# A change to a kernel

A Trainium2 kernel in Tile. Each change is traced through the code before it is run; then its result is given, and at the end why.

## The inputs

From the reference program:

~~~python
D_MODEL = 1024
BATCH = 1
SEQ = 256
DEPTH = 2
GRID_W = 64
MEM_LEN = 256
HEAD_DIM = 64
DA_HEADS = 4
DA_VDIM = 2 * HEAD_DIM
DA_QK = DA_HEADS * 2 * HEAD_DIM
DA_V = DA_HEADS * DA_VDIM
Q_BLOCK = 128
NA_HEADS = 8
NA_W = NA_HEADS * HEAD_DIM
NA_WIN_ROWS = 8
NA_WIN_COLS = 16
NA_QCOLS = 16
NA_KCOLS = 32
SC_W = 512
SC_K = 3
N_BRANCH = 3
BRANCH_W = 512
IN_SPLITS = (DA_QK, DA_QK, DA_V, NA_W, NA_W, NA_W, SC_W, SC_W, SC_W, N_BRANCH * D_MODEL)
IN_COLS = 7680
XA_HEADS = 4
XA_DIM = D_MODEL // XA_HEADS
D_FF = 2816
FFN_K = 3
ROPE_THETA = 10000.0
LN_EPS = 1e-5
D_MIX = D_MODEL
POOL_WIDTH = D_MIX // 4
POOL_WINDOWS = (2, 4, 8, 16)
POOL_GROUP = POOL_WIDTH // len(POOL_WINDOWS)
MOBA_WIDTH = D_MIX // 4
MOBA_HEADS = MOBA_WIDTH // HEAD_DIM
MOBA_BLOCK = 256
MOBA_TOPK = 3
MOBA_QCHUNK = 32
DIL_WIDTH = D_MIX // 4
DIL_HEADS = DIL_WIDTH // HEAD_DIM
DILATIONS = ((128, 1), (512, 4), (2048, 16))
CONV_WIDTH = D_MIX - POOL_WIDTH - MOBA_WIDTH - DIL_WIDTH
CONV_KERNEL = 31
def setup_inputs(seed=0):
    out = dict(first_inputs(seed))
    for name, value in second_inputs(seed + 1).items():
        if name != "x":
            out[name + "_2"] = value
    return out
def setup_inputs(seed=0):
    import zlib
    import numpy as np
    out = dict(_drawn_inputs(seed))
    spreads = {}
    factors = {'lam_q1': 6.622,
     'lam_q2': 4.96,
     'lam_k2': 7.276,
     'subln_g': 24.818,
     'rpb': 38.629,
     'ffn_conv_b': 8.0,
     'conv_b_2': 6.724,
     'conv_ln_b_2': 8.0}
    for name, (base, spread) in spreads.items():
        noise = np.random.default_rng([zlib.crc32(name.encode()), seed]).standard_normal(out[name].shape)
        drawn = base * np.exp(spread * noise) if base else spread * noise
        out[name] = __import__('jax').numpy.asarray(drawn.astype(out[name].dtype))
    for name, factor in factors.items():
        out[name] = (out[name] * factor).astype(out[name].dtype)
    return out
~~~

## The kernel

This version passes the check below. Parts that the changes do not touch are left out, as marked.

~~~python
import math
from contextlib import ExitStack
import numpy as np
import concourse.bass as bass
import concourse.tile as tile
from concourse import mybir
from concourse.masks import make_identity
from concourse._compat import with_exitstack
F32 = mybir.dt.float32
F32R = mybir.dt.float32r
I32 = mybir.dt.int32
AF = mybir.ActivationFunctionType
# ... lines 13 to 17 left out
DFF = 2816
NFF = DFF // 128
# ... lines 20 to 79 left out
def pack_weights(I):
# ... lines 81 to 98 left out
    def cols(w, c0, nk=8):
        return w[:, c0:c0 + 128].reshape(nk, 128, 128).transpose(1, 0, 2)
    out = np.empty((len(ORDER), 128, 2048), np.float32)
    for i, e in enumerate(ORDER):
# ... lines 103 to 109 left out
        elif kind == "UG":
# ... lines 111 to 115 left out
            else:
                a, ao = I["ffn%s_up_2" % n[1]][l], 0
                g, go = I["ffn%s_gate_2" % n[1]][l], 0
            b = np.stack([cols(a, ao + j * 128), cols(g, go + j * 128)], 1)
        elif kind == "B":
# ... lines 121 to 124 left out
            elif n in ("f1", "f2"):
                m = np.concatenate([I["ffn%s_up_2" % n[1]][l][:, :256], I["ffn%s_gate_2" % n[1]][l][:, :256]], 1)
# ... lines 127 to 131 left out
        elif kind == "BK":
            w, _ = sel(n, l)
# ... lines 134 to 138 left out
C_FF, C_SC, C_CV, C_CB, C_PS, C_PW, N_COLS = 0, 176, 200, 324, 328, 332, 588
def pack_cols(I):
    c = np.zeros((128, N_COLS), np.float32)
    for l in range(DEPTH):
        f = np.concatenate([I["ffn_conv_w"][l], I["ffn_conv_b"][l][None]], 0)
        c[:, C_FF + 88 * l:C_FF + 88 * l + 88] = f.reshape(4, NFF, 128).transpose(2, 1, 0).reshape(128, 88)
# ... lines 145 to 147 left out
        c[:, C_PS + 2 * l:C_PS + 2 * l + 2] = I["pool_scale_2"][l].reshape(2, 128).T
# ... lines 149 to 156 left out
def constants():
# ... lines 158 to 160 left out
    rope = np.stack([np.cos(ang), np.sin(ang)], 1).reshape(2, 128, 2, 32).transpose(1, 0, 2, 3)
# ... lines 162 to 166 left out
    c1 = np.concatenate([rope.reshape(128, 128), namask, np.broadcast_to(inv2, (128, 8))], 1).astype(np.float32)
    d = t[:, None] - t[None, :]
    cm = np.where(d >= 0, 0.0, NEG)
    mult = ((d >= 0) & (d <= 128)).astype(int) + ((d >= 0) & (d % 4 == 0)) + ((d >= 0) & (d % 16 == 0))
# ... lines 171 to 177 left out
    return c1, c2, c3
class Gen:
    def __init__(self, nc, tc, T, ctx):
        self.nc, self.tc, self.T, self.ctx = nc, tc, T, ctx
        P = lambda name, bufs, **k: ctx.enter_context(tc.tile_pool(name=name, bufs=bufs, **k))
        self.p_stg = P("stg", 5)
        self.p_hl = P("hl", NHL)
        self.p_one = P("one", 1)
        self.p_xT = P("xT", 1)
        self.p_ring = P("ring", 23)
        self.p_tmp = P("tmp", 8)
        self.p_sm = P("sm", 24)
        PS = bass.MemoryType.PSUM
        self.p_acc = P("acc", 4, space=PS)
        self.p_sc = P("sc", 2, space=PS)
        self.p_tp = P("tp", 2, space=PS)
        self.n = 0
        self.cur = 0
        self.n_dma = 0
        self.n_split = 0
        self.stg = {}
        self.hl = {}
        self.lead = 5
# ... lines 201 to 206 stand in the diff
    def tmp(self, shape, dt=F32):
        return self.p_tmp.tile(shape, dt, tag="tmp", name=self.nm("tmp"))
    def ring(self, shape, dt=F32):
        return self.p_ring.tile(shape, dt, tag="ring", name=self.nm("ring"))
    def pair(self):
        return self.ring([128, 2, 256], F32R)
    def sm(self, n):
        t = self.p_sm.tile([128, 8], F32, tag="sm", name=self.nm("sm"))
        return t[:, :n]
    def acc(self):
        return self.p_acc.tile([128, 512], F32, tag="acc", name=self.nm("acc"))
    def sc(self):
        return self.p_sc.tile([128, 512], F32, tag="sc", name=self.nm("sc"))
    def tp(self):
        return self.p_tp.tile([128, 512], F32, tag="tp", name=self.nm("tp"))
    def dma_w(self):
        i = self.n_dma
        if i >= 2 * len(ORDER):
            return
        t = self.p_stg.tile([128, 1024], F32, tag="stg", name=self.nm("stg"))
        self.nc.sync.dma_start(t, self.T["wpack"][i // 2, :, (i % 2) * 1024:(i % 2) * 1024 + 1024])
        self.stg[i] = t
        self.n_dma += 1
    def split_w(self):
        i = self.n_split
        s = self.stg.pop(i)
        h = self.p_hl.tile([128, 1024], F32R, tag="wh", name=self.nm("wh"))
        l = self.p_hl.tile([128, 1024], F32R, tag="wl", name=self.nm("wl"))
        self.nc.scalar.copy(h, s)
# ... lines 236 to 239 left out
    def pump(self, upto):
        if self.floor is not None:
            upto = min(upto, self.floor + NHL - 1)
        while self.n_split <= min(upto, 2 * len(ORDER) - 1):
# ... lines 244 to 248 left out
    def take(self, key, part):
        assert ORDER[self.cur // 2] == key and self.cur % 2 == part, (ORDER[self.cur // 2], key, part)
        self.pump(self.cur + self.lead)
        r = self.hl.pop(self.cur)
        self.cur += 1
# ... lines 254 to 270 stand in the diff
    def mm3(self, out, lh, ll, rh, rl, start, stop):
        mm = self.nc.tensor.matmul
        mm(out, lh, rh, start=start, stop=False)
        mm(out, lh, rl, start=False, stop=False)
        mm(out, ll, rh, start=False, stop=stop)
    def half_A(self, key, part, out, x, nk=8):
        h, l = self.take(key, part)
        for s in range(8 // nk):
            for k in range(nk):
                c = (s * nk + k) * 128
                xp = x(k)
                self.mm3(out[:, s, :] if nk < 8 else out, h[:, c:c + 128], l[:, c:c + 128], xp[:, 0, :], xp[:, 1, :],
                         k == 0, k == nk - 1)
    def chunk_A(self, key, x, step=True, pool=None):
        ps = (pool or self.acc)()
        p3 = ps.rearrange("p (a b) -> p a b", a=2)
        for s in range(2):
            self.half_A(key, s, p3[:, s, :], x)
            if step:
                self.step()
        return p3
    def group_B(self, keys, x, step=True, ncol=512):
        ps = [self.acc() for _ in range(2)]
        nh = 1024 // ncol
        i, n = 0, len(keys) * 2 * nh
        for key in keys:
            for part in range(2):
                h, l = self.take(key, part)
                for kk in range(nh):
                    xp = x(i)
                    w = slice(kk * ncol, kk * ncol + ncol)
                    for t in range(2):
                        ts = slice(t * 128, t * 128 + 128)
                        o = ps[t][:, :ncol]
                        mm = self.nc.tensor.matmul
                        mm(o, xp[:, 0, ts], h[:, w], start=(i == 0), stop=False)
                        mm(o, xp[:, 0, ts], l[:, w], start=False, stop=False)
                        mm(o, xp[:, 1, ts], h[:, w], start=False, stop=(i == n - 1))
                    i += 1
                if step is True or step == (key[-1], part):
                    self.step()
        return ps
    def group_Bt(self, keys, x, between):
        ps = [self.acc() for _ in range(2)]
        self.hold()
        w = []
        for key in keys:
            for part in range(2):
                h, l = self.take(key, part)
                w.extend((h[:, c:c + 512], l[:, c:c + 512]) for c in (0, 512))
        mm = self.nc.tensor.matmul
        for t in range(2):
            ts = slice(t * 128, t * 128 + 128)
            for i, (h, l) in enumerate(w):
                mm(ps[t], x(i)[:, 0, ts], h, start=(i == 0), stop=False)
                mm(ps[t], x(i)[:, 0, ts], l, start=False, stop=False)
            for i, (h, l) in enumerate(w):
                mm(ps[t], x(i)[:, 1, ts], h, start=False, stop=(i == 7))
# ... lines 329 to 332 left out
    def run_BK(self, keys, x, after_t0, mid=None):
        b = [[self.acc() for _ in range(2)] for _ in range(2)]
        n = 2 * len(keys)
        held = []
        mm = self.nc.tensor.matmul
        def one(t, c, h, l, i):
            xp = x(i)
            ts = slice(t * 128, t * 128 + 128)
            w = slice(c * 512, c * 512 + 512)
            o = b[t][c]
            mm(o, xp[:, 0, ts], h[:, w], start=(i == 0), stop=False)
# ... lines 344 to 365 left out
    def split_to(self, dst_h, dst_l, src, scale=None):
        nc = self.nc
        if scale is None:
            nc.scalar.copy(dst_h, src)
            nc.vector.tensor_sub(dst_l, src, dst_h.bitcast(F32))
        else:
            nc.scalar.activation(dst_h, src, AF.Copy, scale=scale)
            nc.vector.scalar_tensor_tensor(dst_l, src, scale, dst_h.bitcast(F32), op0=ALU.mult, op1=ALU.subtract)
# ... lines 374 to 380 left out
    def rstd(self, v, eps, scale=1.0):
# ... lines 382 to 384 left out
        nc.vector.tensor_scalar(a, v, scale, eps, op0=ALU.mult, op1=ALU.add)
# ... lines 386 to 390 left out
    def ln_chain(self, xs, sums, g, b):
        nc = self.nc
        nm, ns, ss, a = self.sm(1), self.sm(1), self.sm(2), self.sm(1)
        nc.vector.tensor_scalar(ns, sums[:, 0:1], sums[:, 1:2], -1.0 / 32768.0, op0=ALU.add, op1=ALU.mult)
        nc.vector.tensor_scalar(nm, sums[:, 0:1], sums[:, 1:2], -1.0 / 1024.0, op0=ALU.add, op1=ALU.mult)
        for c in range(2):
            q = self.tmp([128, 512])
            nc.scalar.activation(q, xs[c], AF.Square, bias=ns, scale=1.0 / 32.0, accum_out=ss[:, c:c + 1])
        for c in range(2):
            nc.vector.scalar_tensor_tensor(xs[c], xs[c], nm, g[c], op0=ALU.add, op1=ALU.mult)
        nc.vector.tensor_scalar(a, ss[:, 0:1], ss[:, 1:2], LN_EPS, op0=ALU.add, op1=ALU.add)
        r = self.power(a)
        for c in range(2):
            nc.vector.scalar_tensor_tensor(xs[c], xs[c], r, b[c], op0=ALU.mult, op1=ALU.add)
        return xs
    def rms_chain(self, xs, g):
        nc = self.nc
        ss, a = self.sm(2), self.sm(1)
        out = [self.tmp([128, 512]) for _ in range(2)]
        for c in range(2):
            nc.scalar.activation(out[c], xs[c], AF.Square, scale=1.0 / 32.0, accum_out=ss[:, c:c + 1])
        nc.vector.tensor_scalar(a, ss[:, 0:1], ss[:, 1:2], RMS_EPS, op0=ALU.add, op1=ALU.add)
# ... lines 413 to 416 left out
    def transpose_in(self, t, halves, xT):
        nc = self.nc
        for c in range(2):
            p = self.tp()
            for j in range(4):
                nc.tensor.transpose(p[:, j * 128:j * 128 + 128], halves[c][:, j * 128:j * 128 + 128], self.ident)
            p3 = p.rearrange("p (a b) -> p a b", a=4)
            ts = slice(t * 128, t * 128 + 128)
            self.split_to(xT[:, 4 * c:4 * c + 4, 0, ts], xT[:, 4 * c:4 * c + 4, 1, ts], p3)
    def new_xT(self):
        return self.p_xT.tile([128, 8, 2, 256], F32R, tag="xT", name=self.nm("xT"))
# ... lines 428 to 444 left out
    def comb_ln(self, v, ps, s):
        self.nc.vector.scalar_tensor_tensor(v, v, ALPHA, ps, op0=ALU.mult, op1=ALU.add, accum_out=s)
# ... lines 447 to 449 left out
    def rms_end(self, keys, x, scale, gap, final=False):
        nc = self.nc
        g = self.bcast_rows(gap, D)
        def comb(v, ps, s=None):
            nc.vector.scalar_tensor_tensor(v, ps, scale, v, op0=ALU.mult, op1=ALU.add)
# ... lines 455 to 460 left out
            for c in range(2):
                nc.sync.dma_start(self.T["out"][0, t * 128:t * 128 + 128, c * 512:c * 512 + 512], out[c])
        finish(1, self.run_BK(keys, x, lambda banks: finish(0, banks)))
        return None, None
# ... lines 465 to 471 stand in the diff
                yield
                continue
# ... lines 474 to 499 stand in the diff
                nc.vector.reciprocal(rd, d["den"])
# ... lines 501 to 506 stand in the diff
                if d["nk"][0] == 256:
                    nc.scalar.copy(PT, d["tp"])
                else:
                    nc.scalar.copy(PT[:, 0], d["tp"][:, 0])
                    nc.scalar.copy(PT[:, 1, 1], d["tp"][:, 1, 1])
                d["PT"] = PT
            if line[1]:
                d = line[1]
                nk = d["nk"]
                sc3 = d["sc"].rearrange("p (a b) -> p a b", a=2)
                mx, nmx, den = self.sm(2), self.sm(2), self.sm(2)
                Pt = self.tmp([128, 2, 256])
# ... lines 519 to 521 left out
                else:
                    src = Pt
                    for m in range(2):
                        nc.vector.tensor_tensor_reduce(out=Pt[:, m, :nk[m]], in0=sc3[:, m, :nk[m]], in1=d["bias"](m), op0=ALU.add,
                                                       op1=ALU.max, scale=1.0, scalar=-3e38, accum_out=mx[:, m:m + 1])
                nc.vector.tensor_scalar(nmx, mx, -1.0, None, op0=ALU.mult)
                for m in range(2):
# ... lines 529 to 534 stand in the diff
    def norm_plain(self, Pt, rd, nk):
        for m in range(2):
            self.nc.vector.tensor_scalar(Pt[:, m, :nk[m]], Pt[:, m, :nk[m]], rd[:, m:m + 1], None, op0=ALU.mult)
        return Pt
    def heads_unit(self, qT, kT, v, i, bias, nk, dst, vc, done=None):
        nc = self.nc
        r = slice(64 * i, 64 * i + 64)
        def A(sc):
            for t in range(2):
                nc.tensor.matmul(sc[:, t, :nk[t]], qT[r, t * 128:t * 128 + 128], kT[r, :nk[t]], start=True, stop=True)
        def C(PT, o):
            full = nk[0] == 256
            vs = slice(vc + 64 * i, vc + 64 * i + 64)
            nc.tensor.matmul(o[r, :256], v[0][:, vs], PT[:, 0, :, :].rearrange("p a b -> p (a b)"), start=True, stop=False)
            if full:
                nc.tensor.matmul(o[r, :256], v[1][:, vs], PT[:, 1, :, :].rearrange("p a b -> p (a b)"), start=False, stop=True)
            else:
                nc.tensor.matmul(o[r, 128:256], v[1][:, vs], PT[:, 1, 1, :], start=False, stop=True)
        def post(o):
            self.split_to(dst[r, 0, :], dst[r, 1, :], o[r, :256])
            if done:
                done()
        return dict(A=A, C=C, post=post, nk=nk, bias=bias, norm=self.norm_plain)
    def setup(self):
# ... lines 559 to 561 left out
        self.ident = one.tile([128, 128], F32, name="ident")
        self.mhalf = one.tile([128, 8], F32, name="mhalf")
        self.cols = one.tile([128, N_COLS], F32, name="cols")
# ... lines 565 to 567 left out
        self.c1 = one.tile([128, 200], F32, name="c1")
    def first(self, ctx):
# ... lines 570 to 574 left out
        mraw = [self.ring([128, 2, 256]) for _ in range(4)]
# ... lines 576 to 583 left out
        for _ in range(3):
# ... lines 585 to 587 left out
        make_identity(nc, self.ident)
        nc.gpsimd.dma_start(self.c1, T["c1"])
        nc.gpsimd.dma_start(self.cols, T["cols"])
# ... lines 591 to 598 left out
        for k in range(4):
            self.split_to(memT[:, 2 * k:2 * k + 2, 0, :], memT[:, 2 * k:2 * k + 2, 1, :], mraw[k])
            if k < 2:
                self.pump(k)
        def emb(t):
            sums = self.sm(2)
            for c in range(2):
                nc.vector.tensor_scalar(self.halves(t)[c], self.halves(t)[c], 1.0, 0.0, op0=ALU.mult, op1=ALU.add,
# ... lines 607 to 617 left out
        for l in range(DEPTH):
            xT, tr1 = self.mixer1(l, xT, tr1, pna)
            xT, tr1 = self.cross(l, xT, tr1)
            if l == 0:
                self.sides.append(self.small_setup2())
            xT, tr1 = self.ffn1(l, xT, tr1)
        return xT, tr1
    def small_setup(self, lamr):
        nc = self.nc
        for l in range(DEPTH):
            e = []
            for i in range(2):
                pr = self.tmp([128, 64])
# ... lines 631 to 634 left out
                e.append(x)
            nc.vector.scalar_tensor_tensor(self.lam[:, l:l + 1], e[0], LAM_INIT[l], e[1], op0=ALU.add, op1=ALU.subtract)
            nc.vector.tensor_scalar(self.subg[:, l, :], self.subg[:, l, :], 1.0 - LAM_INIT[l], None, op0=ALU.mult)
    def small_setup2(self):
# ... lines 639 to 642 left out
        inv = self.c1[:, 192:200]
# ... lines 644 to 647 left out
        for b in (9, 21, 33):
            c = math.floor(rest * 2.0 ** b) / 2.0 ** b
            parts.append(c)
            rest -= c
        parts.append(rest)
        M = 12582912.0
        r = ang
        for rnd in range(2):
# ... lines 656 to 658 left out
            nc.vector.tensor_scalar(kh, r, 1.0 / (two_pi * 4096.0), M, op0=ALU.mult, op1=ALU.add)
            nc.vector.tensor_scalar(kh, kh, M, 4096.0, op0=ALU.subtract, op1=ALU.mult)
            nc.vector.tensor_scalar(k, r, 1.0 / two_pi, None, op0=ALU.mult)
            nc.vector.tensor_sub(kl, k, kh)
            nc.vector.tensor_scalar(kl, kl, M, None, op0=ALU.add)
            nc.vector.tensor_scalar(kl, kl, M, None, op0=ALU.subtract)
            yield
            for c in parts:
                yield
                for q in (kh, kl):
                    nc.vector.scalar_tensor_tensor(r, q, -c, r, op0=ALU.mult, op1=ALU.add)
        yield
# ... lines 671 to 674 left out
        for j in range(2):
            nc.scalar.activation(self.cs2[:, :, 0, 8 * j:8 * j + 8], self.trig[:, 1], AF.Sin, bias=hp, scale=-1.0)
        nc.scalar.activation(self.cs2[:, :, 1, 0:8], r, AF.Sin, scale=-1.0)
        nc.scalar.activation(self.cs2[:, :, 1, 8:16], r, AF.Sin)
    def xk(self, l, cs, done=None):
        for c in cs:
            ps = self.chunk_A(("A", "xa_k", l, c), lambda k: self.memT[:, k, :, :])
            self.nc.scalar.copy(self.KT[:, 2 * c:2 * c + 2, :], ps)
            if done is not None:
                self.defer(1, lambda c=c: done.append(c))
    def xv(self, l, g, step=True):
        ps = self.group_B([("B", "xa_v", l, g, i) for i in range(2)], lambda k: self.memT[:, k, :, :], step)
        r = []
        for t in range(2):
            v = self.ring([128, 512])
            self.nc.scalar.copy(v, ps[t])
            r.append(v)
        return r
# ... lines 693 to 709 stand in the diff
        ps = self.group_Bt([("B", "vb", l, 0, i) for i in range(2)], x, tr1)
        vb = [self.ring([128, 512]) for _ in range(2)]
        nc.scalar.copy(vb[0], ps[0])
        nc.vector.tensor_copy(vb[1], ps[1])
        qbT, kbT = [], []
        for n, lst, scale in (("qb", qbT, 0.125), ("kb", kbT, 1.0)):
            for c in range(2):
                ps = self.chunk_A(("A", n, l, c), x)
                t = self.ring([128, 2, 256])
                nc.scalar.activation(t, ps, AF.Copy, scale=scale)
                lst.append(t)
        if l == 0:
            self.small_setup(self.lamr)
        yb = [self.pair() for _ in range(4)]
        units = []
        na_m = self.c1[:, 128:192]
        bias = {}
        def na_bias(hp):
            if hp not in bias:
                b = pna.tile([128, 2, 384], F32, tag="nab", name=self.nm("nab"))
                nc.gpsimd.dma_start(b, T["rpb"][l, hp])
                b4 = b.rearrange("p h (r c) -> p (h r) c", c=64)
                nc.gpsimd.tensor_tensor(b4, b4, na_m[:, None, :].to_broadcast([128, 12, 64]), op=ALU.add)
# ... lines 733 to 736 left out
        for hp in range(4):
            for i in range(2):
                units.append(self.heads_unit(qbT[hp // 2][:, hp % 2, :], kbT[hp // 2][:, hp % 2, :], vb, i, na(hp, i),
                                             [256, 256], yb[hp], 128 * hp))
        qkaT = [[], []]
# ... lines 742 to 748 stand in the diff
            def A(sc):
                q, k = qkaT[0][h // 2], qkaT[1][h // 2]
                for t in range(2):
                    nc.tensor.matmul(sc[:, t, :], q[r, h % 2, t * 128:t * 128 + 128], k[r, h % 2, :], start=True, stop=True)
            def norm(Pt, rd, nk):
                if m == 0:
                    first[h] = self.norm_plain(Pt, rd, nk)
                    return None
                r2 = self.sm(2)
                nc.vector.tensor_scalar(r2, rd, self.lam[:, l:l + 1], -1.0, op0=ALU.mult, op1=ALU.mult)
                w = first[h]
                for t in range(2):
                    nc.vector.scalar_tensor_tensor(w[:, t, :], Pt[:, t, :], r2[:, t:t + 1], w[:, t, :], op0=ALU.mult, op1=ALU.add)
                return w
            def C(PT, o):
                for t in range(2):
                    for c in range(2):
                        nc.tensor.matmul(o[:, t * 128:t * 128 + 128], PT[:, c, t, :], va[c][:, h * 128:h * 128 + 128],
                                         start=(c == 0), stop=(c == 1))
            def post(o):
                y = self.tmp([128, 2, 128])
                ya_nat[h] = y
                nc.scalar.copy(y, o[:, :256].rearrange("p (a b) -> p a b", a=2))
                ss = self.sm(2)
                for t in range(2):
                    sq = self.tmp([128, 128])
                    nc.scalar.activation(sq, y[:, t, :], AF.Square, accum_out=ss[:, t:t + 1])
                rr = self.rstd(ss, LN_EPS, 1.0 / 128)
                for t in range(2):
                    nc.vector.scalar_tensor_tensor(y[:, t, :], y[:, t, :], rr[:, t:t + 1], self.subg[:, l, :], op0=ALU.mult, op1=ALU.mult)
            def post2():
# ... lines 780 to 791 stand in the diff
                units.append(diff_unit(h, m))
        side = self.attend(units)
        self.sides.append(side)
# ... lines 795 to 815 stand in the diff
        nc.vector.tensor_copy(va[1], ps[1])
        yc = []
        for c in range(2):
            ps = self.chunk_A(("A", "gc", l, c), x)
            gc = self.tmp([128, 2, 256])
            nc.scalar.copy(gc, ps)
            ps = self.chunk_A(("A", "hc", l, c), x)
            nc.vector.tensor_tensor(gc, ps, gc, op=ALU.mult)
            y = self.tmp([128, 2, 256])
            for s in range(2):
                w = lambda j: self.cols[:, C_SC + 12 * l + 3 * (2 * c + s) + j:C_SC + 12 * l + 3 * (2 * c + s) + j + 1]
                nc.scalar.activation(y[:, s, :], gc[:, s, :], AF.Copy, scale=w(1))
                nc.vector.scalar_tensor_tensor(y[:, s, 1:], gc[:, s, :255], w(0), y[:, s, 1:], op0=ALU.mult, op1=ALU.add)
                nc.vector.scalar_tensor_tensor(y[:, s, :255], gc[:, s, 1:], w(2), y[:, s, :255], op0=ALU.mult, op1=ALU.add)
            ps = self.chunk_A(("A", "gb", l, c), x)
            nc.vector.tensor_tensor(y, ps, y, op=ALU.mult)
            for s in range(2):
# ... lines 833 to 842 stand in the diff
                for j in range(2):
                    ps = self.chunk_A(("A", "gate%d" % i, l, 2 * c + j), x)
                    g = self.tmp([128, 2, 256])
                    nc.scalar.activation(g, ps, AF.Sigmoid)
# ... lines 847 to 853 stand in the diff
                        macc[m] = self.ring([128, 2, 256])
                        nc.vector.tensor_tensor(macc[m], ps, gs[j], op=ALU.mult)
                    else:
                        nc.vector.tensor_tensor(gs[j], ps, gs[j], op=ALU.mult)
                        nc.vector.tensor_tensor(macc[m], macc[m], gs[j], op=ALU.add)
                    if i == 0:
                        for s in range(2):
                            p = self.pair()
                            self.split_to(p[:, 0, :], p[:, 1, :], macc[m][:, s, :])
                            merged.append(p)
        return self.ln_end([("BK", "mix_out", l, k) for k in range(4)], lambda i: merged[i], T["ln_g"][l, 0], T["ln_b"][l, 0])
    def cross(self, l, xT, tr1):
# ... lines 866 to 870 left out
        def unit(h):
            def A(sc):
                for t in range(2):
                    for f in range(2):
                        nc.tensor.matmul(sc[:, t, :], qT[h][:, f, t * 128:t * 128 + 128], KT[:, 2 * h + f, :], start=(f == 0),
                                         stop=(f == 1))
            def C(PT, o):
                o3 = o.rearrange("p (a b) -> p a b", a=2)
                for f in range(2):
                    vc = (h % 2) * 256 + f * 128
                    for c in range(2):
                        nc.tensor.matmul(o3[:, f, :], V[h // 2][c][:, vc:vc + 128], PT[:, c, :, :].rearrange("p a b -> p (a b)"),
                                         start=(c == 0), stop=(c == 1))
            def post(o):
                o3 = o.rearrange("p (a b) -> p a b", a=2)
                for f in range(2):
                    p = self.pair()
                    self.split_to(p[:, 0, :], p[:, 1, :], o3[:, f, :])
                    oT.append(p)
            return dict(A=A, C=C, post=post, nk=[256, 256], bias=None, norm=self.norm_plain,
                        ready=lambda: len(qT) > h and len(kok) > h, ready_c=lambda: len(vok) > h // 2)
        side = self.attend([unit(h) for h in range(4)])
        self.sides.append(side)
        vok = []
        def q(h):
            ps = self.chunk_A(("A", "xa_q", l, h), x)
            t = self.ring([128, 2, 256])
            nc.scalar.activation(t, ps, AF.Copy, scale=1.0 / 16.0)
            self.defer(1, lambda: qT.append(t))
        def v(g):
            V.append(self.xv(l, g))
            self.defer(1, lambda: vok.append(g))
# ... lines 903 to 918 left out
        def get(i):
            while len(oT) <= i:
                self.step()
            return oT[i]
        return self.ln_end([("BK", "xa_o", l, k) for k in range(4)], get, T["ln_g"][l, 1], T["ln_b"][l, 1])
    def ffn1(self, l, xT, tr1):
# ... lines 925 to 927 left out
        def gated(j, g, u):
            a, s, p = self.tmp([128, 256]), self.tmp([128, 256]), self.pair()
            c = C_FF + 88 * l + 4 * j
            w = [self.cols[:, c + i:c + i + 1] for i in range(4)]
            nc.scalar.activation(a, g, AF.Identity, bias=w[3], scale=w[1])
            nc.vector.scalar_tensor_tensor(a[:, 1:], g[:, :255], w[0], a[:, 1:], op0=ALU.mult, op1=ALU.add)
            nc.vector.scalar_tensor_tensor(a[:, :255], g[:, 1:], w[2], a[:, :255], op0=ALU.mult, op1=ALU.add)
            def rest():
                nc.scalar.activation(s, a, AF.Silu)
                nc.vector.tensor_tensor(a, u, s, op=ALU.mult)
                self.split_to(p[:, 0, :], p[:, 1, :], a)
            self.defer(1, rest)
            hT.append(p)
        ps = self.group_Bt([("B", "ffu", l, 0, i) for i in range(2)], x, tr1)
        uT = [self.ring([128, 2, 256]) for _ in range(2)]
        def u_in(t):
            nat = self.tmp([128, 512])
            nc.scalar.copy(nat, ps[t])
            p = self.tp()
            for j in range(4):
                nc.tensor.transpose(p[:, j * 128:j * 128 + 128], nat[:, j * 128:j * 128 + 128], self.ident)
            p3 = p.rearrange("p (a b) -> p a b", a=4)
            for j in range(2):
                nc.scalar.copy(uT[j][:, :, t * 128:t * 128 + 128], p3[:, 2 * j:2 * j + 2, :])
        for c in range(2):
            g = self.chunk_A(("A", "ffg", l, c), x)
            if c == 0:
                for t in range(2):
                    u_in(t)
            for s in range(2):
                gated(2 * c + s, g[:, s, :], uT[c][:, s, :])
        for j in range(4, NFF):
            ps = self.chunk_A(("UG", "ffn", l, j), x, pool=self.acc if j < NFF - 2 else self.sc)
            gated(j, ps[:, 1, :], ps[:, 0, :])
        keys = [("BK", "ffn_o", l, k) for k in range(NFF // 2)]
        if l + 1 < DEPTH:
            return self.ln_end(keys, lambda i: hT[i], T["ln_g"][l, 2], T["ln_b"][l, 2])
        g, b = self.bcast_rows(T["ln_g"][l, 2], D), self.bcast_rows(T["ln_b"][l, 2], D)
        rg = self.bcast_rows(T["ffn1_norm_2"][0], D)
        return self.norm_end(keys, lambda i: hT[i], self.comb_ln,
                             lambda t, sums: self.rms_chain(self.ln_chain(self.halves(t), sums, g, b), rg))
    def second(self, ctx, xT, tr1):
        nc, T = self.nc, self.T
        p2 = ctx.enter_context(self.tc.tile_pool(name="second", bufs=1))
# ... lines 972 to 975 left out
        self.cacc = [p2.tile([128, 256], F32, name="cacc%d" % c) for c in range(2)]
# ... lines 977 to 986 left out
    def swiglu(self, l, which, xT, tr1, gap, final=False):
# ... lines 988 to 992 left out
        nat = []
        for t in range(2):
            s = self.tmp([128, 256])
            nc.scalar.activation(s, pb[t][:, 256:], AF.Silu)
            nc.vector.tensor_tensor(s, pb[t][:, :256], s, op=ALU.mult)
            nat.append(s)
        def first():
            p = self.tp().rearrange("p (a b) -> p a b", a=2)
            for t in range(2):
                for j in range(2):
                    nc.tensor.transpose(p[:, j, t * 128:t * 128 + 128], nat[t][:, j * 128:j * 128 + 128], self.ident)
            for j in range(2):
                hT.append(self.pair())
                self.split_to(hT[j][:, 0, :], hT[j][:, 1, :], p[:, j, :])
        for j in range(2, NFF):
            ps = self.chunk_A(("UG", n, l, j), x, pool=self.acc if j < NFF - 2 else self.sc)
            if j == 2:
                first()
            s, p = self.tmp([128, 256]), self.pair()
            nc.scalar.activation(s, ps[:, 1, :], AF.Silu)
            nc.vector.tensor_tensor(s, ps[:, 0, :], s, op=ALU.mult)
            self.split_to(p[:, 0, :], p[:, 1, :], s)
            hT.append(p)
        return self.rms_end([("BK", n + "_o", l, k) for k in range(NFF // 2)], lambda i: hT[i], 0.5, gap, final=final)
    def rope_part(self, ps, t):
        nc = self.nc
        x = self.tmp([128, 512])
        nc.scalar.copy(x, ps)
        x3 = x.rearrange("p (h d) -> p h d", h=8)
        a, b = self.tmp([128, 8, 16]), self.tmp([128, 8, 16])
        cb = self.cs2[:, t, 0, None, :].to_broadcast([128, 8, 16])
        nc.vector.tensor_tensor(a, x3[:, :, 0:16], cb, op=ALU.mult)
        nc.vector.tensor_tensor(b[:, :, 0:8], x3[:, :, 8:16], self.cs2[:, t, 1, None, 0:8].to_broadcast([128, 8, 8]), op=ALU.mult)
        nc.vector.tensor_tensor(b[:, :, 8:16], x3[:, :, 0:8], self.cs2[:, t, 1, None, 8:16].to_broadcast([128, 8, 8]), op=ALU.mult)
        nc.vector.tensor_tensor(x3[:, :, 0:16], a, b, op=ALU.add)
        return x
    def qk2(self, n, l, x, tr1=None):
        nc = self.nc
        keys = [("B", n, l, 0, i) for i in range(2)]
        ps = self.group_Bt(keys, x, tr1) if tr1 else self.group_B(keys, x)
        q, k = self.ring([128, 2, 256]), self.ring([128, 2, 256])
        nat = [self.rope_part(ps[t], t) for t in range(2)]
        done = []
        def turn(t):
            p = self.tp()
            for j in range(4):
# ... lines 1039 to 1047 stand in the diff
    def conv_side(self, l, mix, done):
        nc = self.nc
        n = 0
        for j in range(31):
            for c in range(2):
                w = self.cols[:, C_CV + 62 * l + 31 * c + j:C_CV + 62 * l + 31 * c + j + 1]
                v = self.hpad[c][:, j:j + 256]
                if j == 0:
                    nc.vector.tensor_scalar(self.cacc[c], v, w, self.cols[:, C_CB + 2 * l + c:C_CB + 2 * l + c + 1],
                                            op0=ALU.mult, op1=ALU.add)
                else:
                    nc.vector.scalar_tensor_tensor(self.cacc[c], v, w, self.cacc[c], op0=ALU.mult, op1=ALU.add)
                n += 1
# ... lines 1061 to 1071 stand in the diff
            nc.vector.bn_aggr(mv, st)
            r = self.rstd(mv[:, 1:2], LN_EPS)
# ... lines 1074 to 1090 stand in the diff
        nc, T = self.nc, self.T
        x = lambda k: xT[:, k, :, :]
        mix = [self.pair() for _ in range(8)]
        done = set()
        qd, kd, rdy_d = self.qk2("qkd", l, x, tr1)
        qm, km, rdy_m = self.qk2("qkm", l, x)
        v, vok = [], []
        def units(q, k, cst, vc, m0, ready):
            nk = [128, 256]
            us = [self.heads_unit(q[:, hp, :], k[:, hp, :], v, i, lambda t: self.c2[:, cst, t, :nk[t]], nk, mix[m0 + hp],
                                  vc + 128 * hp, (lambda m=m0 + hp: done.add(m)) if i else None)
# ... lines 1102 to 1105 left out
        side = self.attend(units(qd, kd, 1, 256, 4, rdy_d) + units(qm, km, 0, 0, 2, rdy_m))
        self.sides.append(side)
        for c in range(2):
            ps = self.chunk_A(("UG", "cv", l, c), x)
            s = self.tmp([128, 256])
            nc.scalar.activation(s, ps[:, 1, :], AF.Sigmoid)
            nc.vector.tensor_tensor(self.hpad[c][:, 30:286], ps[:, 0, :], s, op=ALU.mult)
        conv = self.conv_side(l, mix, done)
        self.sides.append(conv)
        vps = self.group_B([("B", "vmd", l, 0, i) for i in range(2)], x)
        for t in range(2):
            v.append(self.ring([128, 512]))
            nc.scalar.copy(v[t], vps[t])
        self.defer(1, lambda: vok.append(1))
        ps = self.group_B([("P", "pl", l)], x, ncol=256)
        up = self.tmp([128, 2, 256])
        for t in range(2):
            nc.scalar.copy(up[:, t, :], ps[t][:, :256])
        pT = self.tmp([128, 2, 256])
        def pool1():
            po = self.tp().rearrange("p (a b) -> p a b", a=2)
            for g in range(4):
# ... lines 1128 to 1144 stand in the diff
        def get(i):
            m = 2 * ks[i // 2] + i % 2
            while m not in done:
                self.step()
            return mix[m]
# ... lines 1150 to 1152 left out
def build(ctx, tc, T):
    nc = tc.nc
    with tc.manual_schedule():
        g = Gen(nc, tc, T, ctx)
        g.setup()
        with ExitStack() as c1:
            xT, tr1 = g.first(c1)
        with ExitStack() as c2:
            g.second(c2, xT, tr1)
def arrays_of(inputs):
    I = {k: np.asarray(v) for k, v in inputs.items()}
    c1, c2, c3 = constants()
    a = {
# ... lines 1166 to 1168 left out
        "cols": pack_cols(I),
# ... lines 1170 to 1173 left out
        "c1": c1, "c2": c2, "c3": c3,
# ... lines 1175 to 1189 left out
~~~

## The check

Each version is built for the chip and then run in the instruction-level simulator with its race detector on. The run must end, and the outputs must be finite and agree with the reference within bounds. A version can fail by a data race, a semaphore race, a deadlock, NaN or inf, wrong values, a read of memory that it has not written, or a refusal by the build. The simulator fills memory that was never written with NaN and refuses most reads of bytes that still belong to an earlier tile. Tile gives a tile its slot at its first write; tiles of one tag take their slots in the order in which the code first writes them, while other ready work may be reordered; a deadlock over slots is found when the kernel is built. The race detector takes semaphore waits and drains, with what follows from them, as order. Queue order serves between TensorE's matmuls and transposes, except in the row-tile case below; on another engine it does not order a compute instruction's write after an earlier compute instruction's read, whatever the distance. It also counts as data races, when nothing orders them, two engines on one PSUM bank and 32-partition quadrant, reads included; two matmuls from different row tiles of one tiling mode into one bank and quadrant; and two Pool instructions in which different Q7 cores both read or both write the same 16 partitions, the cores being counted from each operand's start partition. A wait on an engine's compute instruction covers its earlier compute instructions. Most reads of SBUF or PSUM bytes last written under another tensor's name are refused, padding included.

## Change 1, to the kernel above

~~~diff
--- before.py
+++ after.py
@@ -201,6 +201,7 @@
         self.floor = None
         self.sides = []
         self.later = []
+        self.early = []
     def nm(self, s):
         self.n += 1
         return "%s_%d" % (s, self.n)
@@ -254,17 +255,22 @@
         return r
     def defer(self, n, fn):
         self.later.append([n, fn])
+    def first_next(self, fn):
+        self.early.append(fn)
     def step(self):
+        early, self.early = self.early, []
+        for f in early:
+            f()
+        for s in list(self.sides):
+            try:
+                next(s)
+            except StopIteration:
+                self.sides.remove(s)
         for d in list(self.later):
             d[0] -= 1
             if d[0] <= 0:
                 self.later.remove(d)
                 d[1]()
-        for s in list(self.sides):
-            try:
-                next(s)
-            except StopIteration:
-                self.sides.remove(s)
     def drain(self, s):
         while s in self.sides:
             self.step()
@@ -465,7 +471,7 @@
     def attend(self, units):
         nc = self.nc
         todo = list(units)
-        line = [None] * 8
+        line = [None] * 9
         yes = lambda: True
         while True:
             if line[4] and not line[4].get("ready_c", yes)():
@@ -474,26 +480,10 @@
             u = None
             if todo and todo[0].get("ready", yes)():
                 u = dict(todo.pop(0))
-            line = [u] + line[:7]
+            line = [u] + line[:8]
             if not todo and not any(line):
                 return
             tail = lambda i: line[i] if line[i] and not line[i].get("half") else None
-            if line[0]:
-                d = line[0]
-                d["sc"] = self.sc()
-                d["A"](d["sc"].rearrange("p (a b) -> p a b", a=2))
-            if tail(3):
-                d = tail(3)
-                p = self.tp()
-                p4 = p.rearrange("p (c m q) -> p c m q", m=2, c=2)
-                for m in range(2):
-                    for c in range(d["nk"][m] // 128):
-                        nc.tensor.transpose(p4[:, c, m, :], d["P"][:, m, c * 128:c * 128 + 128], self.ident)
-                d["tp"] = p4
-            if tail(5):
-                d = tail(5)
-                d["o"] = self.sc()
-                d["C"](d["PT"], d["o"])
             if line[2]:
                 d = line[2]
                 rd = self.sm(2)
@@ -501,6 +491,8 @@
                 d["P"] = d["norm"](d["Pt"], rd, d["nk"])
             if tail(6):
                 tail(6)["post"](tail(6)["o"])
+            if line[8] and "post3" in line[8]:
+                line[8]["post3"]()
             if tail(4):
                 d = tail(4)
                 PT = self.tmp([128, 2, 2, 128])
@@ -529,6 +521,22 @@
                     nc.scalar.activation(Pt[:, m, :nk[m]], src[:, m, :nk[m]], AF.Exp, bias=nmx[:, m:m + 1], scale=1.0,
                                          accum_out=den[:, m:m + 1])
                 d["Pt"], d["den"] = Pt, den
+            if tail(3):
+                d = tail(3)
+                p = self.tp()
+                p4 = p.rearrange("p (c m q) -> p c m q", m=2, c=2)
+                for m in range(2):
+                    for c in range(d["nk"][m] // 128):
+                        nc.tensor.transpose(p4[:, c, m, :], d["P"][:, m, c * 128:c * 128 + 128], self.ident)
+                d["tp"] = p4
+            if tail(5):
+                d = tail(5)
+                d["o"] = self.tp()
+                d["C"](d["PT"], d["o"])
+            if line[0]:
+                d = line[0]
+                d["sc"] = self.sc()
+                d["A"](d["sc"].rearrange("p (a b) -> p a b", a=2))
             if line[7] and "post2" in line[7]:
                 line[7]["post2"]()
             yield
@@ -693,17 +701,15 @@
     def rope_full(self, ps, t):
         nc = self.nc
         p4 = ps.rearrange("p (m h d) -> p m h d", m=8, h=2)
-        cos = self.c1[:, t * 64:t * 64 + 32]
-        sin = self.c1[:, t * 64 + 32:t * 64 + 64]
-        a, b = self.tmp([128, 8, 2, 32]), self.tmp([128, 8, 2, 32])
-        sb = sin[:, None, :].to_broadcast([128, 8, 32])
-        cb = cos[:, None, :].to_broadcast([128, 8, 32])
-        for h in range(2):
+        cb = self.c1[:, t * 64:t * 64 + 32][:, None, :].to_broadcast([128, 8, 32])
+        sb = self.c1[:, t * 64 + 32:t * 64 + 64][:, None, :].to_broadcast([128, 8, 32])
+        a = self.tmp([128, 8, 2, 32])
+        def piece(h):
+            b = self.tmp([128, 8, 32])
             nc.vector.tensor_tensor(a[:, :, h, :], p4[:, :, h, :], cb, op=ALU.mult)
-            nc.vector.tensor_tensor(b[:, :, h, :], p4[:, :, 1 - h, :], sb, op=ALU.mult)
-        nc.vector.tensor_tensor(a[:, :, 0, :], a[:, :, 0, :], b[:, :, 0, :], op=ALU.subtract)
-        nc.vector.tensor_tensor(a[:, :, 1, :], a[:, :, 1, :], b[:, :, 1, :], op=ALU.add)
-        return a.rearrange("p m h d -> p (m h d)")
+            nc.vector.tensor_tensor(b, p4[:, :, 1 - h, :], sb, op=ALU.mult)
+            nc.vector.tensor_tensor(a[:, :, h, :], a[:, :, h, :], b, op=ALU.add if h else ALU.subtract)
+        return a.rearrange("p m h d -> p (m h d)"), piece
     def mixer1(self, l, xT, tr1, pna):
         nc, T = self.nc, self.T
         x = lambda k: xT[:, k, :, :]
@@ -742,7 +748,7 @@
         turned = []
         va = []
         ya_nat = {}
-        ya = [self.pair() for _ in range(4)]
+        ya = []
         first = {}
         def diff_unit(h, m):
             r = slice(64 * m, 64 * m + 64)
@@ -780,12 +786,17 @@
                 p = self.tp()
                 for t in range(2):
                     nc.tensor.transpose(p[:, t * 128:t * 128 + 128], ya_nat[h][:, t, :], self.ident)
-                self.split_to(ya[h][:, 0, :], ya[h][:, 1, :], p[:, :256])
+                ya_nat[h] = p
+            def post3():
+                p = ya_nat[h]
+                y = self.pair()
+                self.split_to(y[:, 0, :], y[:, 1, :], p[:, :256])
+                ya.append(y)
             u = dict(A=A, nk=[256, 256], bias=None, norm=norm, ready=lambda: len(turned) == 4)
             if m == 0:
                 u["half"] = True
             else:
-                u.update(C=C, post=post, post2=post2)
+                u.update(C=C, post=post, post2=post2, post3=post3)
             return u
         for h in range(4):
             for m in range(2):
@@ -795,21 +806,22 @@
         for i, n in enumerate(("qa", "ka")):
             ps = self.group_B([("B", n, l, 0, j) for j in range(2)], x)
             qkaT[i].extend(self.ring([128, 2, 256]) for _ in range(2))
-            nat = [None, None]
-            def rope(t, nat=nat, ps=ps):
-                nat[t] = self.rope_full(ps[t], t)
+            nat = [self.rope_full(ps[t], t) for t in range(2)]
             def turn(t, i=i, nat=nat):
                 p = self.tp()
                 for j in range(4):
-                    nc.tensor.transpose(p[:, j * 128:j * 128 + 128], nat[t][:, j * 128:j * 128 + 128], self.ident)
+                    nc.tensor.transpose(p[:, j * 128:j * 128 + 128], nat[t][0][:, j * 128:j * 128 + 128], self.ident)
                 p3 = p.rearrange("p (a b) -> p a b", a=4)
-                for j in range(2):
-                    nc.scalar.activation(qkaT[i][j][:, :, t * 128:t * 128 + 128], p3[:, 2 * j:2 * j + 2, :], AF.Copy,
-                                         scale=0.125 if i == 0 else 1.0)
-                turned.append(t)
+                def out():
+                    for j in range(2):
+                        nc.scalar.activation(qkaT[i][j][:, :, t * 128:t * 128 + 128], p3[:, 2 * j:2 * j + 2, :], AF.Copy,
+                                             scale=0.125 if i == 0 else 1.0)
+                    turned.append(t)
+                self.first_next(out)
             for t in range(2):
-                self.defer(1 + t, lambda t=t, rope=rope: rope(t))
-                self.defer(3 + t, lambda t=t, turn=turn: turn(t))
+                for h in range(2):
+                    self.defer(1 + 2 * t + h, lambda f=nat[t][1], h=h: f(h))
+                self.defer(4 + 2 * t, lambda t=t, turn=turn: turn(t))
         ps = self.group_B([("B", "va", l, 0, i) for i in range(2)], x)
         va.extend(self.ring([128, 512]) for _ in range(2))
         nc.scalar.copy(va[0], ps[0])
@@ -833,10 +845,13 @@
                 p = self.pair()
                 self.split_to(p[:, 0, :], p[:, 1, :], y[:, s, :])
                 yc.append(p)
-        self.drain(side)
+        def ya_k(k):
+            while len(ya) <= k:
+                self.step()
+            return ya[k]
         macc = [None] * 4
         merged = []
-        ys = {0: ya, 1: yb, 2: yc}
+        ys = {0: ya_k, 1: lambda k: yb[k], 2: lambda k: yc[k]}
         for i in (2, 1, 0):
             for c in range(2):
                 gs = []
@@ -847,7 +862,7 @@
                     gs.append(g)
                 for j in range(2):
                     ps = self.acc().rearrange("p (a b) -> p a b", a=2)
-                    self.half_A(("A4", "br%d" % i, l, c), j, ps, lambda k: ys[i][k], nk=4)
+                    self.half_A(("A4", "br%d" % i, l, c), j, ps, ys[i], nk=4)
                     self.step()
                     m = 2 * c + j
                     if i == 2:
@@ -1039,9 +1054,11 @@
                 nc.tensor.transpose(p[:, j * 128:j * 128 + 128], nat[t][:, j * 128:j * 128 + 128], self.ident)
             p3 = p.rearrange("p (a b) -> p a b", a=4)
             ts = slice(t * 128, t * 128 + 128)
-            nc.scalar.activation(q[:, :, ts], p3[:, 0:2, :], AF.Copy, scale=0.125)
-            nc.vector.tensor_copy(k[:, :, ts], p3[:, 2:4, :])
-            done.append(t)
+            def out():
+                nc.scalar.activation(q[:, :, ts], p3[:, 0:2, :], AF.Copy, scale=0.125)
+                nc.scalar.copy(k[:, :, ts], p3[:, 2:4, :])
+                done.append(t)
+            self.first_next(out)
         self.defer(2, lambda: turn(0))
         self.defer(3, lambda: turn(1))
         return q, k, lambda: len(done) == 2
@@ -1061,11 +1078,13 @@
                 if n % 5 == 0:
                     yield
         yield
-        y2 = []
+        ps = []
         for t in range(2):
             p = self.tp()
             for c in range(2):
                 nc.tensor.transpose(p[:, c * 128:c * 128 + 128], self.cacc[c][:, t * 128:t * 128 + 128], self.ident)
+            ps.append(p)
+        def norm(t, p):
             st = self.p_sm.tile([128, 6], F32, tag="st", name=self.nm("st"))
             nc.vector.bn_stats(st, p[:, :256])
             mv = self.sm(2)
@@ -1074,17 +1093,23 @@
             y = self.tmp([128, 256])
             nc.vector.scalar_tensor_tensor(y, p[:, :256], mv[:, 0:1], self.cln[:, l, 0, :], op0=ALU.subtract, op1=ALU.mult)
             nc.vector.scalar_tensor_tensor(y, y, r, self.cln[:, l, 1, :], op0=ALU.mult, op1=ALU.add)
-            y2.append(y)
-            yield
+            return y
+        y2 = []
+        self.first_next(lambda: y2.extend(norm(t, ps[t]) for t in range(2)))
+        yield
+        yield
         p = self.tp()
         p3 = p.rearrange("p (a b) -> p a b", a=2)
         for t in range(2):
             for c in range(2):
                 nc.tensor.transpose(p3[:, c, t * 128:t * 128 + 128], y2[t][:, c * 128:c * 128 + 128], self.ident)
-        s = self.tmp([128, 2, 256])
-        nc.scalar.activation(s, p3, AF.Silu)
-        for c in range(2):
-            self.split_to(mix[6 + c][:, 0, :], mix[6 + c][:, 1, :], s[:, c, :])
+        def fin():
+            s = self.tmp([128, 2, 256])
+            nc.scalar.activation(s, p3, AF.Silu)
+            for c in range(2):
+                self.split_to(mix[6 + c][:, 0, :], mix[6 + c][:, 1, :], s[:, c, :])
+        self.first_next(fin)
+        yield
         done.update((6, 7))
         yield
     def mixer2(self, l, xT, tr1):
@@ -1128,17 +1153,19 @@
                 r = slice(64 * (g % 2), 64 * (g % 2) + 64)
                 nc.tensor.matmul(po[r, g // 2, :], up[:, 0, 64 * g:64 * g + 64], self.band[:, 0, g, :], start=True, stop=False)
                 nc.tensor.matmul(po[r, g // 2, 128:], up[:, 1, 64 * g:64 * g + 64], self.band[:, 1, g, 128:], start=False, stop=True)
-            nc.scalar.copy(pT, po)
+            self.first_next(lambda: nc.scalar.copy(pT, po))
         def pool2():
             pm = self.tp().rearrange("p (a b) -> p a b", a=2)
             pw = self.cols[:, C_PW + 128 * l:C_PW + 128 * l + 128].rearrange("p (a b) -> p a b", a=2)
             for g in range(4):
                 r = slice(64 * (g % 2), 64 * (g % 2) + 64)
                 nc.tensor.matmul(pm[r, g // 2, :], pw[r, g // 2, :], pT[r, g // 2, :], start=True, stop=True)
-            for c in range(2):
-                self.split_to(mix[c][:, 0, :], mix[c][:, 1, :], pm[:, c, :],
-                              scale=self.cols[:, C_PS + 2 * l + c:C_PS + 2 * l + c + 1])
-            done.update((0, 1))
+            def out():
+                for c in range(2):
+                    self.split_to(mix[c][:, 0, :], mix[c][:, 1, :], pm[:, c, :],
+                                  scale=self.cols[:, C_PS + 2 * l + c:C_PS + 2 * l + c + 1])
+                done.update((0, 1))
+            self.first_next(out)
         self.defer(1, pool1)
         self.defer(2, pool2)
         ks = W_OUT
~~~

### Trace

1. The hunks, in order.
   - `__init__`, `first_next`, `step`: a new list `early` runs first, then the sides, then the `later` list (formerly `later`, then the sides).
   - `attend`: the line grows to 9. ACT and DVE stages move ahead of the PE stages. `d["o"]` moves from tag `sc` (2 banks) to tag `tp` (2 banks). `post3` is added at line[8].
   - `rope_full`: returns `a` and a `piece(h)`; `b` becomes [128, 8, 32].
   - `mixer1`: `ya` pairs (tag `ring`) are made in `post3`. `post2` leaves its `tp` tile to be read a step later.
   - `turn` for qa/ka: the reads of `p` move into `out`, queued by `first_next`. Defers become 1+2t+h and 4+2t.
   - `drain(side)` gives way to `ya_k`.
   - `qk2`: the same `out` split; the k copy moves from DVE to ACT.
   - `conv_side`: two `tp` tiles live at once, read in an `early` function; `fin` likewise.
   - `pool1`, `pool2`: their reads of `tp` move into `early`.

2. `rope_full` values. `piece(0)` gives a0 = p0·cos − p1·sin; `piece(1)` gives a1 = p1·cos + p0·sin. `b` is wholly written before it is read. Each instruction takes at most one PSUM input (`p4`), the other being `c1` in SBUF; the third has two SBUF inputs, both from partition 0. This matches the old arithmetic and is legal.

3. Lifetime of the `acc` tiles. The qa `group_B` steps are numbered 1 to 4 from the creation of the side. The qa pieces run at 1+2t+h = 1, 2, 3, 4 steps later, so at steps 5 to 8, during the ka group. The qa pair and the ka pair fill four banks. The va group writes after step 8, when all qa reads have been issued. The ka pieces run at steps 9 to 12. Four banks are enough.

4. `ya_k`. Can `ya[k]` be asked for too early? `while len(ya) <= k: self.step()` drives the side until `post3` appends. Heads leave the pipeline in order, so index k is head k. The appended pair is written by `split_to` before any matmul reads it. This closes.

5. The `sc` tag now has a single user in `attend`, line[0]. A tile written in one step is read at line[1] in the next, before the next A. Two banks suffice.

6. The `tp` tag has two banks. Who holds them at the end of a step of the side?
   - `tail(3)`: `p = self.tp()`, read at `tail(4)` in the next step by `nc.scalar.copy(PT, d["tp"])`. Call it T.
   - `tail(5)`: `d["o"] = self.tp()`, read at `tail(6)` in the next step by `post`. For neighbourhood units this is `split_to`, an ACT copy followed by a DVE subtract. Call it O.

   Both banks are therefore held after any step in which lines 3 and 5 are full.

7. Neighbourhood units by hand. The side holds 8 such units first, none half. Unit u enters at step u; `tail(3)` is live at steps 4 to 11 and `tail(5)` at 6 to 13. No printed `ready` delays them, since `heads_unit` returns none. At step 8, `tail(3)` is unit 5 and `tail(5)` is unit 3, so T and O occupy the two banks.

8. What runs later in step 8? `self.defer(4 + 2 * t, ...)` registered after qa's step 4 fires at step 8 for t = 0. The `later` list now comes after the sides, so `turn` does `p = self.tp()` and four transposes: a third tile X, after T and O in PE order. X's first write needs T or O released.

9. Is a first write ahead of the releasing read always fatal? The passing code shows that it is not. There, line[0] and `tail(5)` both drew from `sc`, and A was written ahead of the same step's `post` and line[1] reads. PE simply waited while ACT and DVE proceeded, since their reads did not depend on the blocked matmul. The question is whether the reads that free T or O depend on X.

10. ACT order at step 9. `early` runs first: `out` issues two `nc.scalar.activation(qkaT..., p3...)` reading X. Only after that comes `tail(6)["post"]`, whose first instruction is the ACT copy of O, and then `tail(4)`, whose ACT copy reads T. The chain:
    - ACT `out` waits for the transposes into X.
    - X waits for a free `tp` bank.
    - O is freed only after the ACT copy in `post`; T only after the ACT copy of `PT`.
    - Both ACT copies stand behind `out` on ACT.

    The Trainium skill's PSUM page states that ScalarE's queue is strict FIFO, so ACT cannot pass `out` once it is issued in this order. Whichever bank X is to take, the ring closes.

11. Could the order of ACT be altered to avoid it? Tile may reorder other ready work, which would put the O copy ahead of `out`. But the body stands in `with tc.manual_schedule():`, and the whole `step`/`defer` machinery is written to place instructions by hand. If that context keeps each engine's code order, the cycle is certain; the printed lines do not show its inside.

12. Other places with the same excess. In difference units the half units alternate, so lines 3, 5 and 7 hold m = 1 units together: T, O and the tile of `post2`. In the next step ACT does `post` (copy of O) before `post3`, so the tile of `post2` can take O's bank if any free bank serves; that place alone need not cycle. In `conv_side` two `tp` tiles follow T and O, and `norm` in `early` reads them on DVE ahead of the `split_to` subtract that frees O. `qk2` and the pools repeat the `first_next` pattern.

13. The rest. k in `qk2` by ACT copy from PSUM is legal. `y2` is filled in the `early` call of the step after `ps` was written, before the side resumes for the second pair of transposes. `fin` also precedes the `done.update`. No unwritten read appears.

14. Weighing. The arithmetic, names and engines hold. The fault is the load on two `tp` banks: moving `o` to `tp` while readers of the deferred tiles go first on ACT gives the cycle of step 10, first met at step 8 of `mixer1`. It falls away only if the scheduler reorders ACT. The expected outcome is a slot deadlock found at the build.

Verdict before the run: it deadlocks (chance of passing: 27 in 100).

### Result

The version deadlocked.

~~~text
DeadlockException: Deadlock detected!
Tile tp_236_1193 (needed by I-1194, InstMatmult from kernel.py::813) is waiting for a slot of tag 'tp' of pool 'tp' (bufs=2); all of that tag's slots are held by tp_233_1182, tp_234_1187.
Tile stg_258_1261 (needed by I-1262, InstDMACopy from kernel.py::228) is waiting for a slot of tag 'stg' of pool 'stg' (bufs=5); all of that tag's slots are held by stg_186_1002, stg_198_1047, stg_212_1098, stg_225_1148, stg_246_1212.
If the tiles on a line above must be live at the same time, raise bufs= for their tag or give some of them another tag.
  line 1213, in kernel: with tile.TileContext(nc) as tc:
~~~

## Trying a fix

Steps 6 to 10 found it: tp_233_1182 and tp_234_1187 are likely T and O, and tp_236_1193, wanted by I-1194, is X; the stg line likely follows from the stalled kernel. A repair can take one resident out of tp's two banks; O fits in sc.

~~~diff
--- before.py
+++ after.py
@@ -532,5 +532,5 @@
             if tail(5):
                 d = tail(5)
-                d["o"] = self.tp()
+                d["o"] = self.sc()
                 d["C"](d["PT"], d["o"])
             if line[0]:
~~~

Each attend step then leaves T and at most one deferred tile in tp, and O and A in sc; all four are read before the next step's PE writes. Two banks per tag suffice. The risk is conv_side, with two tp tiles at once: by count its transposes come at step 18 of the mixer2 side, after the last T at step 15, if the left-out ready_c waits on vok. Overlap on tmp is a smaller risk. Chance of passing: 82 in 100.

The patched version passed the check.

The pass confirms that two `tp` and two `sc` banks now suffice; the patched version was not run on a chip. The patch cures the fault by undoing one line of the change. "all four are read before the next step's PE writes" fails when `ready_c` holds `attend` at its `continue`: T and A can then stay unread while `later` still runs. The count for `conv_side`, another place to guard, guesses at left-out lines and was not tested alone.

## Why change 1 failed

The rule is that, where each engine keeps its code order, a tile's first write may wait for a slot only if the reads that free the slot do not stand, on their own engine, behind a read of that tile. It comes from the code's two slots, its ACT order and the message. Before the change `d["o"]` came from `sc`, and `turn` read its `tp` tile at once.

On a chip. The build stops while the instructions are being ordered, so no program exists and nothing reaches a chip.

The trace in hindsight. Steps 6 to 10 decided it and hold.

Recounted: defer 4 after qa's fourth step gives step 8, with unit 5 at `tail(3)` and unit 3 at `tail(5)`. The message does not number the step, but two matmuls for `o` fit a neighbourhood unit.

Step 11's doubt, whether Tile would reorder ACT, rested on an unseen context; the result settles that it did not rescue the order.

Step 12's `conv_side` doubt was not tested alone. By the count under the try, which assumes that the left-out `ready_c` waits on `vok`, step 12 is wrong that those two tiles follow T and O: the last T is written at step 15 and the last O at step 17, and step 18 issues `post`'s reads of that O before `conv_side` writes. The patched version keeps its two `tp` tiles in one step and passes.

To carry over. When a read of a PSUM tile is postponed to the next step, or a tile moves to another tag, count the tiles of that tag held across the step. If they exceed the tag's slots, check on each reading engine that the reads which free the slot the new tile takes are issued before the read of the new tile.
